# Layer-0 MLP: a third column quad moved from seven-product blocks to direct products, with unit order, prefetch, side-work timing and weight layout adjusted

A Trainium2 kernel in Tile, reviewed for correctness before it was run.

## The reference

~~~python
import jax, jax.numpy as jnp
from jax import lax
import numpy as np
D_MODEL = 1024
BATCH = 1
SEQ = 512
DEPTH = 2
N_MIXERS = 3
POOL_WINDOWS = (2, 4, 8, 16)
POOL_GROUPS = len(POOL_WINDOWS)
POOL_GROUP_DIM = D_MODEL // POOL_GROUPS
SGU_CHUNK = 128
SGU_WIDTH = D_MODEL
SGU_HEAD_DIM = 128
SGU_HEADS = SGU_WIDTH // SGU_HEAD_DIM
MLA_HEADS = 16
MLA_Q_LORA = 256
MLA_KV_LORA = 128
MLA_NOPE = 128
MLA_ROPE = 64
MLA_V = 128
ROPE_THETA = 10000.0
Q_BLOCK = 128
D_FF = 4 * D_MODEL
RMS_EPS = 1e-6
LN_EPS = 1e-5
MAX_POS_OFFSET = 4096
N_POOL_LAYERS = len(range(0, DEPTH, N_MIXERS))
N_SGU_LAYERS = len(range(1, DEPTH, N_MIXERS))
N_MLA_LAYERS = len(range(2, DEPTH, N_MIXERS))
kernel_name = 'hybrid_pool_sgu_mla_decoder'
def rmsnorm(x, g):
    xf = x.astype(jnp.float32)
    y = xf * lax.rsqrt(jnp.mean(xf * xf, axis=-1, keepdims=True) + RMS_EPS)
    return (y * g.astype(jnp.float32)).astype(x.dtype)
def layernorm(x, g, b):
    xf = x.astype(jnp.float32)
    mu = jnp.mean(xf, axis=-1, keepdims=True)
    xc = xf - mu
    var = jnp.mean(xc * xc, axis=-1, keepdims=True)
    y = xc * lax.rsqrt(var + LN_EPS)
    return (y * g.astype(jnp.float32) + b.astype(jnp.float32)).astype(x.dtype)
def modulate(h, shift, scale):
    return h * (1.0 + scale[:, None, :]) + shift[:, None, :]
def pool_mixer(h, w, scale):
    B_, S_, _ = h.shape
    hf = h.astype(jnp.float32).reshape(B_, S_, POOL_GROUPS, POOL_GROUP_DIM)
    cs = jnp.cumsum(hf, axis=1)
    cs = jnp.concatenate([jnp.zeros_like(cs[:, :1]), cs], axis=1)
    t = jnp.arange(S_, dtype=jnp.float32)
    outs = []
    for gi, win in enumerate(POOL_WINDOWS):
        csg = cs[:, :, gi]
        upper = csg[:, 1:]
        lower = jnp.concatenate([jnp.zeros_like(csg[:, :win - 1]), csg[:, :S_ - win + 1]], axis=1)
        count = jnp.minimum(t + 1.0, float(win))[None, :, None]
        outs.append((upper - lower) / count - hf[:, :, gi])
    pooled = jnp.stack(outs, axis=2).astype(h.dtype)
    y = jnp.einsum('bsgc,gcd->bsgd', pooled, w).reshape(B_, S_, D_MODEL)
    return y * scale
def sgu_mixer(h, w_in, ln_g, ln_b, w_s, b_s, w_out):
    B_, S_, _ = h.shape
    z = jax.nn.gelu(h @ w_in, approximate=False)
    u, v = jnp.split(z, 2, axis=-1)
    v = layernorm(v, ln_g, ln_b)
    nc = S_ // SGU_CHUNK
    v = v.reshape(B_, nc, SGU_CHUNK, SGU_HEADS, SGU_HEAD_DIM)
    mask = jnp.tril(jnp.ones((SGU_CHUNK, SGU_CHUNK), dtype=bool))
    ws = jnp.where(mask[None], w_s, 0)
    mixed = jnp.einsum('hts,bnshc->bnthc', ws, v) + b_s.T[None, None, :, :, None]
    gated = u * mixed.reshape(B_, S_, SGU_WIDTH)
    return gated @ w_out
def apply_rope(x, cos, sin):
    x1, x2 = jnp.split(x, 2, axis=-1)
    return jnp.concatenate([x1 * cos - x2 * sin, x2 * cos + x1 * sin], axis=-1)
def mla_mixer(h, positions, w_dq_dkv, q_norm_g, kv_norm_g, w_uq, w_ukv, w_o):
    B_, S_, _ = h.shape
    lat = h @ w_dq_dkv
    c_q, c_kv, k_rope = jnp.split(lat, [MLA_Q_LORA, MLA_Q_LORA + MLA_KV_LORA], axis=-1)
    c_q = rmsnorm(c_q, q_norm_g)
    c_kv = rmsnorm(c_kv, kv_norm_g)
    q = (c_q @ w_uq).reshape(B_, S_, MLA_HEADS, MLA_NOPE + MLA_ROPE)
    q_nope, q_rope = jnp.split(q, [MLA_NOPE], axis=-1)
    kv = (c_kv @ w_ukv).reshape(B_, S_, MLA_HEADS, MLA_NOPE + MLA_V)
    k_nope, v = jnp.split(kv, [MLA_NOPE], axis=-1)
    inv_freq = ROPE_THETA ** (-jnp.arange(0, MLA_ROPE, 2, dtype=jnp.float32) / MLA_ROPE)
    ang = positions.astype(jnp.float32)[..., None] * inv_freq
    cos, sin = jnp.cos(ang), jnp.sin(ang)
    q_rope = apply_rope(q_rope.astype(jnp.float32), cos[:, :, None], sin[:, :, None]).astype(h.dtype)
    k_rope = apply_rope(k_rope.astype(jnp.float32), cos, sin).astype(h.dtype)
    sm_scale = (MLA_NOPE + MLA_ROPE) ** -0.5
    nb = S_ // Q_BLOCK
    def to_blocks(t):
        return jnp.moveaxis(t.reshape(B_, nb, Q_BLOCK, *t.shape[2:]), 1, 0)
    k_idx = jnp.arange(S_)
    def attend_block(args):
        qn, qr, blk = args
        s = jnp.einsum('bqhd,bkhd->bhqk', qn, k_nope, preferred_element_type=jnp.float32)
        s = s + jnp.einsum('bqhr,bkr->bhqk', qr, k_rope, preferred_element_type=jnp.float32)
        q_idx = blk * Q_BLOCK + jnp.arange(Q_BLOCK)
        causal = k_idx[None, :] <= q_idx[:, None]
        s = jnp.where(causal[None, None], s * sm_scale, -1e30)
        p = jax.nn.softmax(s, axis=-1).astype(v.dtype)
        return jnp.einsum('bhqk,bkhd->bqhd', p, v)
    out = lax.map(attend_block, (to_blocks(q_nope), to_blocks(q_rope), jnp.arange(nb)))
    out = jnp.moveaxis(out, 0, 1).reshape(B_, S_, MLA_HEADS * MLA_V)
    return out @ w_o
def sq_relu_mlp(h, w1, w2):
    return jnp.square(jax.nn.relu(h @ w1)) @ w2
def setup_inputs(seed: int = 0) -> dict:
    key = jax.random.key(seed)
    ks = jax.random.split(key, 32)
    f32 = jnp.float32
    def nrm(k, shape, std):
        return jax.random.normal(k, shape, f32) * std
    def gain(k, shape):
        return 1.0 + 0.1 * jax.random.normal(k, shape, f32)
    x = jax.random.normal(ks[0], (BATCH, SEQ, D_MODEL), f32)
    c = jax.random.normal(ks[1], (BATCH, D_MODEL), f32)
    offset = jax.random.randint(ks[2], (BATCH, 1), 0, MAX_POS_OFFSET, dtype=jnp.int32)
    positions = (offset + jnp.arange(SEQ, dtype=jnp.int32)[None, :]).astype(jnp.int32)
    return {
        'x': x,
        'c': c,
        'positions': positions,
        'ada_w': nrm(ks[3], (DEPTH, D_MODEL, 6 * D_MODEL), 0.5 * D_MODEL ** -0.5),
        'ada_b': nrm(ks[4], (DEPTH, 6 * D_MODEL), 0.02),
        'norm_mix_g': gain(ks[5], (DEPTH, D_MODEL)),
        'norm_mlp_g': gain(ks[6], (DEPTH, D_MODEL)),
        'pool_w': nrm(ks[7], (N_POOL_LAYERS, POOL_GROUPS, POOL_GROUP_DIM, POOL_GROUP_DIM), POOL_GROUP_DIM ** -0.5),
        'pool_scale': gain(ks[8], (N_POOL_LAYERS, D_MODEL)),
        'sgu_w_in': nrm(ks[9], (N_SGU_LAYERS, D_MODEL, 2 * SGU_WIDTH), D_MODEL ** -0.5),
        'sgu_ln_g': gain(ks[10], (N_SGU_LAYERS, SGU_WIDTH)),
        'sgu_ln_b': nrm(ks[11], (N_SGU_LAYERS, SGU_WIDTH), 0.02),
        'sgu_w_s': nrm(ks[12], (N_SGU_LAYERS, SGU_HEADS, SGU_CHUNK, SGU_CHUNK), SGU_CHUNK ** -0.5),
        'sgu_b_s': gain(ks[13], (N_SGU_LAYERS, SGU_HEADS, SGU_CHUNK)),
        'sgu_w_out': nrm(ks[14], (N_SGU_LAYERS, SGU_WIDTH, D_MODEL), SGU_WIDTH ** -0.5),
        'mla_w_dq_dkv': nrm(ks[15], (N_MLA_LAYERS, D_MODEL, MLA_Q_LORA + MLA_KV_LORA + MLA_ROPE), D_MODEL ** -0.5),
        'mla_q_norm_g': gain(ks[16], (N_MLA_LAYERS, MLA_Q_LORA)),
        'mla_kv_norm_g': gain(ks[17], (N_MLA_LAYERS, MLA_KV_LORA)),
        'mla_w_uq': nrm(ks[18], (N_MLA_LAYERS, MLA_Q_LORA, MLA_HEADS * (MLA_NOPE + MLA_ROPE)), MLA_Q_LORA ** -0.5),
        'mla_w_ukv': nrm(ks[19], (N_MLA_LAYERS, MLA_KV_LORA, MLA_HEADS * (MLA_NOPE + MLA_V)), MLA_KV_LORA ** -0.5),
        'mla_w_o': nrm(ks[20], (N_MLA_LAYERS, MLA_HEADS * MLA_V, D_MODEL), (MLA_HEADS * MLA_V) ** -0.5),
        'mlp_w1': nrm(ks[21], (DEPTH, D_MODEL, D_FF), D_MODEL ** -0.5),
        'mlp_w2': nrm(ks[22], (DEPTH, D_FF, D_MODEL), D_FF ** -0.5),
        'final_g': gain(ks[23], (D_MODEL,)),
    }
def reference(x, c, positions, ada_w, ada_b, norm_mix_g, norm_mlp_g, pool_w, pool_scale,
              sgu_w_in, sgu_ln_g, sgu_ln_b, sgu_w_s, sgu_b_s, sgu_w_out,
              mla_w_dq_dkv, mla_q_norm_g, mla_kv_norm_g, mla_w_uq, mla_w_ukv, mla_w_o,
              mlp_w1, mlp_w2, final_g):
    c_act = jax.nn.silu(c)
    for i in range(DEPTH):
        mod = c_act @ ada_w[i] + ada_b[i]
        sh1, sc1, g1, sh2, sc2, g2 = jnp.split(mod, 6, axis=-1)
        h = modulate(rmsnorm(x, norm_mix_g[i]), sh1, sc1)
        kind, j = i % N_MIXERS, i // N_MIXERS
        if kind == 0:
            y = pool_mixer(h, pool_w[j], pool_scale[j])
        elif kind == 1:
            y = sgu_mixer(h, sgu_w_in[j], sgu_ln_g[j], sgu_ln_b[j], sgu_w_s[j], sgu_b_s[j], sgu_w_out[j])
        else:
            y = mla_mixer(h, positions, mla_w_dq_dkv[j], mla_q_norm_g[j], mla_kv_norm_g[j],
                          mla_w_uq[j], mla_w_ukv[j], mla_w_o[j])
        x = x + g1[:, None, :] * y
        h = modulate(rmsnorm(x, norm_mlp_g[i]), sh2, sc2)
        x = x + g2[:, None, :] * sq_relu_mlp(h, mlp_w1[i], mlp_w2[i])
    return rmsnorm(x, final_g)
_drawn_inputs = setup_inputs
def setup_inputs(seed=0):
    import zlib
    import numpy as np
    out = dict(_drawn_inputs(seed))
    spreads = {}
    factors = {'sgu_ln_g': 4.263, 'sgu_ln_b': 25.86, 'sgu_b_s': 2.839}
    for name, (base, spread) in spreads.items():
        noise = np.random.default_rng([zlib.crc32(name.encode()), seed]).standard_normal(out[name].shape)
        drawn = base * np.exp(spread * noise) if base else spread * noise
        out[name] = __import__('jax').numpy.asarray(drawn.astype(out[name].dtype))
    for name, factor in factors.items():
        out[name] = (out[name] * factor).astype(out[name].dtype)
    return out
~~~

## The kernel before

This version passed the check below.

Parts that the change does not touch are left out, as marked.

~~~python
from contextlib import ExitStack
import concourse.bass as bass
import concourse.tile as tile
from concourse import mybir
from concourse._compat import with_exitstack
F32 = mybir.dt.float32
F32R = mybir.dt.float32r
AF = mybir.ActivationFunctionType
ALU = mybir.AluOpType
PSUM = bass.MemoryType.PSUM
PE = mybir.EngineType.PE
P = 128
D = 1024
S = 512
KD = D // P
NT = S // P
HEADS = 8
RMS_EPS = 1e-6
LN_EPS = 1e-5
SWEEP = 7
LATE = 5
LINE = 128
SHIFT = {"o": 64, "q": 0, "g": 0}
BASE = 32
V_C, V_ADAB, V_MIX, V_MLP, V_N = 0, 8, 104, 120, 136
def c_sc(n, k):
    return 24 * n + 2 * k
def c_sh(n, k):
    return 24 * n + 2 * k + 1
def c_g(n, k):
    return 24 * n + 16 + k
LOADS = """
    x m20 ag2 m22 m21 m23 gt11 pw2 gt10 m12 m10 m13 m11 m33 ag0 m01 pw1 m02 m00 m03 m32 m30 ag3 pw0 m31
    n11 pw3 raw0 n00 n21 n01 raw1
"""
WORK = """
    cab edge sq0 rowc sq2 sq3 sq1V rms m20 m22 rowp m21 m23 gt11 fin2 bandr gm2 win2 we2 gt10 pd2 win1 m12
    pr2 win3 m10 gc1 m11 bc1 ad21 m13 gm0 ad20 sm23 fin1 m33 we1 pd1 win0 m01 sm22 m02 m00 m03 pr1 ad10
    fin0 pd0 m32 gm3 m30 we0 pr0 m31 fin3 sm10 pd3 ad11 we3 sm21 sm11 hi0 pr3 sm20 ad00 sm13 sm12 sm01
    ad01 sm02 sm03 n00 tn2 sm00 tn0 ad30 s3 ad31 n01 sm30 sm31 sm33 sm32 td2 tot td0 tn3 nf0 n21 n11 tn1
    diag td3 td1 lo0
"""
GM = [0, 2, 3]
GT = [1]
BUSY = {"rowc": 10, "gm2": 7, "win2": 3, "gm3": 2, "rb": 2, "sweep": 4}
EARLY = 2
COLUMNS = (0, 5, 8, 11, 14, 17, 20, 23, 26, 29, 32, 35, 38, 41, 44, 47, 50, 53, 56, 64, 64, 64, 64, 64)
A_PARTS = (0, 0, 1, 3, 4)
@with_exitstack
def decoder_kernel(ctx: ExitStack, tc: tile.TileContext, xtok, vecs, rows, fgrow, ada0, adag, ada1, pool_w, w1s, w1, w1f, w1b, w2, w2e, w_v, w_u, w_o, wsT, lnp, bs, out):
    nc = tc.nc
    V, A, G, T = nc.vector, nc.scalar, nc.gpsimd, nc.tensor
    ctx.enter_context(tc.manual_schedule(engines={PE}))
    big = ctx.enter_context(tc.tile_pool(name="big", bufs=1))
    w4 = ctx.enter_context(tc.tile_pool(name="w4", bufs=3))
    wts = ctx.enter_context(tc.tile_pool(name="wts", bufs=5))
    cp = ctx.enter_context(tc.tile_pool(name="cp", bufs=1))
    sm = ctx.enter_context(tc.tile_pool(name="sm", bufs=3))
    ps = ctx.enter_context(tc.tile_pool(name="ps", bufs=4, space=PSUM))
    xz = ctx.enter_context(tc.tile_pool(name="xz", bufs=4, space=PSUM))
    ALL = slice(None)
    tok = [slice(P * t, P * t + P) for t in range(NT)]
    def shift(pool, words):
        if words % LINE:
            pool.tile([P, words % LINE], F32, name="shift", tag=f"shift{len(shifts)}", bufs=1)
            shifts.append(words)
    shifts = []
    def f32(t):
        return t.bitcast(F32)
    def bank(name, pool=None):
        pool = pool or ps
        return pool.tile([P, S], F32, name=name, tag="mm" if pool is ps else "xz")
    vec = cp.tile([P, V_N], F32, name="vec")
    nc.sync.dma_start(vec, vecs)
    ones = cp.tile([P, P], F32, name="ones")
    V.memset(ones, 1.0)
    mhalf = cp.tile([P, 4], F32, name="mhalf")
    G.memset(mhalf, -0.5)
    ident = cp.tile([P, P], F32, name="ident")
    G.memset(ident, 0.0)
    G.affine_select(out=ident, in_=ident, compare_op=ALU.not_equal, fill=1.0, base=0, pattern=[[-1, P]], channel_multiplier=1)
    mods = [cp.tile([P, 48], F32, name=f"mods{i}") for i in range(2)]
    scl = [[cp.tile([P, KD], F32, name=f"scl{i}{n}") for n in range(2)] for i in range(2)]
    GAP = 16
    shift(big, BASE - GAP)
    def hparts(gap):
        t = big.tile([P, 2 * KD * S + GAP], F32R, name="hb", tag="hb")
# ... lines 88 to 90 left out
    x_ = [big.tile([P, 2, D], F32, name=f"x{h}", tag=f"x{h}") for h in range(2)]
    shift(big, GAP)
    cb = big.tile([P, D], F32, name="cb")
    gb_ = [big.tile([P, D], F32, name="gb", tag="gb")]
# ... lines 95 to 99 left out
    def mod(i, c):
        return mods[i][:, c : c + 1]
    def raw4(src):
        r = w4.tile([P, D], F32, name="raw", tag="w4")
        nc.sync.dma_start(r, src)
        return r
    def wtile(tag, dt=F32R):
        return wts.tile([P, D], dt, name=tag, tag=tag)
# ... lines 108 to 132 left out
    def mm3(o, w, m, first, last, two=None, half=None, **kw):
        (wh, wl), (mh, ml) = w, m
        if len(mh.shape) > len(o.shape):
            o = o.rearrange("p (s h) -> p s h", h=2)
            two, half = two and two // 2, half and half // 2
        for c in (slice(0, half), slice(half, None)) if half else (ALL,):
            T.matmul(o[:, c], wl, mh[:, c], start=first and not c.start, stop=False, **kw)
        T.matmul(o, wh, ml, start=False, stop=False, **kw)
        for c in (slice(0, two), slice(two, None)) if two else (ALL,):
            T.matmul(o[:, c], wh, mh[:, c], start=False, stop=last and c.stop is None, **kw)
    def finish_mods(i, b, pm):
        V.tensor_tensor(mods[i][:, 2 * b : 2 * b + 2], pm, vec[:, V_ADAB + 48 * i + 2 * b : V_ADAB + 48 * i + 2 * b + 2], ALU.add)
        n, q = divmod(b, 12)
        if q < 8:
            g0 = (V_MIX, V_MLP)[n] + 8 * i + q
            V.scalar_tensor_tensor(scl[i][n][:, q : q + 1], mod(i, 2 * b), 1.0, vec[:, g0 : g0 + 1], ALU.add, ALU.mult)
    pmv = {}
    def ada_load(src, get):
        r = get()
        nc.sync.dma_start(r, src)
        return r
    def ada_tile(i, t, r, late=False):
        b, j = divmod(t, 2)
        if j == 0:
            pmv[i, b] = sm.tile([P, 2], F32, name="pmv", tag="pmv")
# ... lines 158 to 162 left out
    def get_gb():
        return big.tile([P, D], F32, name="ada", tag="gb")
# ... lines 165 to 168 left out
    def get4():
        return w4.tile([P, D], F32, name="ada", tag="w4")
    h32, xd = [], []
    dram = ctx.enter_context(tc.tile_pool(name="dram", bufs=1, space=bass.MemoryType.DRAM))
    def spill(h, queue=G):
        xd.append(dram.tile([P, 2, D], F32, name=f"xd{h}{len(h32)}"))
        queue.dma_start(xd[h], x_[h])
    def spread_cols(cols, name):
        po = bank("pb")[0:KD, 0:P]
        T.transpose(po, cols, ident)
        r = sm.tile([KD, P], F32, name="line", tag="line", bufs=1)
        A.activation(r, po, AF.Copy)
        line = dram.tile([KD, P], F32, name=name)
        G.dma_start(line, r)
        gb_[0] = big.tile([P, D], F32, name="gb", tag="gb")
        G.dma_start(gb_[0], line.rearrange("(o k) p -> o (k p)", o=1).to_broadcast([P, D]))
    def power(v, n):
        r = sm.tile([P, n], F32, name="rr", tag=f"rr{n}")
        G.tensor_tensor(r, v, mhalf[:, 0:n], ALU.pow)
        return r
    def rsqrt(src, mul, eps, n):
        v = sm.tile([P, n], F32, name="rv", tag=f"rv{n}")
        V.tensor_scalar(v, src, mul, eps, ALU.mult, ALU.add)
        return power(v, n)
    vy = ctx.enter_context(tc.tile_pool(name="vy", bufs=1))
    def ytile(name):
        return vy.tile([P, NT, D], F32, name=name, tag="y")
# ... lines 196 to 198 left out
    with (
        tc.tile_pool(name="st", bufs=1) as st,
        tc.tile_pool(name="st2", bufs=2) as st2,
        tc.manual_schedule(engines={mybir.EngineType.DVE, mybir.EngineType.Activation, mybir.EngineType.SP}),
    ):
        row = st.tile([P, D], F32, name="row")
        for r in range(3):
            (nc.sync, nc.scalar)[r > 0].dma_start(row[32 * r : 32 * r + 1], rows[r : r + 1])
        W = P + 16
        band = st.tile([P, 2, 4, W], F32, name="band")
# ... lines 209 to 215 left out
        edge = st.tile([P, 16], F32, name="edge")
# ... lines 217 to 225 left out
        ss = cp.tile([P, NT], F32, name="ss")
        sqs = {e: st.tile([P, D], F32, name=f"sq{j}") for j, e in enumerate((V, A))}
# ... lines 228 to 233 left out
        ca = st.tile([P, KD], F32, name="ca")
        A.activation(ca, vec[:, V_C : V_C + KD], AF.Silu)
        cab = st.tile([P, KD, P], F32, name="cab")
        psb = st.tile([P, D], F32, name="psb")
        def busy(name, o, what=None):
            what = cab.rearrange("p k c -> p (k c)") if what is None else what
            n = min(256, what.shape[-1])
            for _ in range(BUSY.get(name, 0)):
                T.matmul(o[:, 0:n], ones, what[:, 0:n], start=True, stop=True)
        def spread_row(o, r, f):
# ... lines 244 to 249 left out
        bandr = st.tile([P, NT, 4, W], F32, name="bandr")
        rt = []
        def rms():
            v0 = sm.tile([P, NT], F32, name="rv4", tag="rv4")
# ... lines 254 to 261 left out
        pw = st.tile([P, KD, 256], F32, name="pw")
        def places(name):
            kind = name.rstrip("0123456789")
            if kind == "n" and int(name[1]) > 1:
                return slots[0:1]
            return [slots[(nslot[0] + j) % len(slots)] for j in range({"ag": 2, "m": 1, "gt": 1, "n": 1}.get(kind, 0))]
        def load(name):
            kind, d = name.rstrip("0123456789"), [int(c) for c in name if c.isdigit()]
            for j, (pool, tag) in enumerate(places(name)):
                r = pool.tile([P, D], F32, name="ada", tag=tag) if pool is w4 else wtile(tag, F32)
                src = {"ag": lambda g: adag[GM.index(g), j], "m": lambda g, q: ada0[4 * g + q], "gt": lambda g, q: ada0[32 + 2 * GT.index(g) + q], "n": lambda k, q: ada0[16 + 2 * k + q]}[kind]
                nc.sync.dma_start(r, src(*d))
                tiles[name, j] = r, tag, len(taken[tag])
# ... lines 275 to 284 left out
        def loads():
            def free(pool, tag):
                bufs = 3 if pool is w4 else 5
                return len(taken[tag]) < bufs or taken[tag][-bufs]
            while queue and all(free(*at) for at in places(queue[0])):
                load(queue.pop(0))
        def take(name, j=0):
# ... lines 292 to 297 left out
        b0 = st.tile([P, KD], F32, name="b0")
        pm4 = [sm.tile([P, 4], F32, name="pm4", tag=f"pm4{g}", bufs=1) for g in range(4)]
        pmg = [sm.tile([P, 2], F32, name="pmg", tag=f"pmg{g}", bufs=1) for g in range(4)]
        def m(g, j):
            column(f"m{g}{j}", pm4[g][:, j : j + 1])
        def fin(g):
            win = 2 << g
            c, k = slice(4 * g, 4 * g + 4), slice(2 * g, 2 * g + 2)
            V.tensor_tensor(mods[0][:, c], pm4[g], vec[:, V_ADAB + c.start : V_ADAB + c.stop], ALU.add)
            V.scalar_tensor_tensor(scl[0][0][:, k], mods[0][:, c.start : c.stop : 2], 1.0, vec[:, V_MIX + k.start : V_MIX + k.stop], ALU.add, ALU.mult)
            sh = mods[0][:, c.start + 1 : c.stop : 2]
            V.scalar_tensor_tensor(b0[:, k], sh, win * (1.0 / win), sh, ALU.mult, ALU.subtract)
        pgs, dgs = {}, {}
# ... lines 311 to 320 left out
        def gc(g):
            pm = pmg[g]
            dg = dgs[g] = st2.tile([P, 2, P], F32, name="dgg", tag="dgg")
            V.tensor_tensor(pm, pm, vec[:, V_ADAB + c_g(0, 2 * g) : V_ADAB + c_g(0, 2 * g) + 2], ALU.add)
            for j in range(2):
                A.activation(dg[:, j], ident, AF.Copy, scale=pm[:, j : j + 1])
# ... lines 327 to 329 left out
        def we(g):
            gp = st2.tile([P, 256], F32, name="gp", tag="gp")
# ... lines 332 to 343 left out
        def pooled(g):
            for k in (2 * g, 2 * g + 1):
                pds[k] = st2.tile([P, S], F32, name="pd", tag=f"pd{k % 2}")
# ... lines 347 to 354 left out
        ssg = st.tile([P, NT, 4], F32, name="ssg")
# ... lines 356 to 373 left out
        def n_(k, j):
            if k not in pm2:
                pm2[k] = sm.tile([P, 2], F32, name="pm2", tag="pmv")
# ... lines 377 to 383 left out
        def sweep_load(k):
            r = st2.tile([P, D], F32, name="raw", tag="raw")
# ... lines 386 to 392 left out
        s3 = sm.tile([P, NT], F32, name="s3", tag="s3", bufs=1)
        diag = st.tile([P, NT, P], F32, name="diag")
# ... lines 395 to 411 left out
        def norm_hi(k):
            t = ht[k] = st2.tile([P, S], F32, name="ht", tag="ht")
# ... lines 414 to 420 left out
        work = dict(
            rowc=lambda: spread_row(cb, 0, AF.Silu),
            rowp=lambda: spread_row(psb, 2, AF.Copy),
            cab=lambda: V.tensor_copy(cab, ca.unsqueeze(2).to_broadcast([P, KD, P])),
            sq=lambda t, on=A: squares(ss[:, t : t + 1], t, slice(0, D), on),
            sm=sums_of, rms=rms, edge=edges, bandr=bands, m=m, n=n_, nf=n_fin, fin=fin, gm=gm, gt=gt, gc=gc, bc=bc, we=we,
            win=windows, pd=pooled, pr=product, ad=add, tn=turn, td=turned, s=lambda _: sum3(), tot=tot,
            diag=spread_norms, hi=sweep_hi, lo=sweep_lo,
        )
# ... lines 430 to 437 left out
        for k in range(KD):
# ... lines 439 to 449 left out
                sweep_lo(k + 1)
            else:
                norm_lo(k)
            norm_32(k)
            (xh, xl), (wh, wl) = apart(H(k, ALL)), wk[k][1:]
            fs = [slice(P * f, P * f + P) for f in range(SWEEP)]
            for f in range(EARLY):
                o = sweep[f].rearrange("p (s h) -> p s h", h=2)
                T.matmul(o, wl[:, fs[f]], xh, start=(k == 0), stop=False)
                T.matmul(o, wh[:, fs[f]], xh, start=False, stop=False)
            for f in range(EARLY):
                o = sweep[f].rearrange("p (s h) -> p s h", h=2)
                T.matmul(o, wh[:, fs[f]], xl, start=False, stop=(k == KD - 1))
            for f in range(EARLY, SWEEP):
                mm3(sweep[f], ((wh[:, fs[f]], wl[:, fs[f]])), (xh, xl), k == 0, k == KD - 1)
        first_column = [ada_load(ada1[0], get_gb)]
        for h in range(2):
            spill(h, nc.scalar)
    ORDER = (1, 5, 6, 3, 7, 2, 4)
    ORDER2 = (1, 2, 5, 6, 3, 7, 4)
    IN_X = (1, 6, 7, 4)
    CHAIN = {5: (0, 1), 6: (1, 1), 4: (1, 0)}
    def parts(o, a):
        A.activation(o[0], a, AF.Copy)
        V.tensor_tensor(o[1], a, f32(o[0]), ALU.subtract)
    FROM = (2, 2)
    def mlp(i, first, extra, last, ending):
        with (
            tc.tile_pool(name="gq", bufs=3) as gq,
            tc.tile_pool(name="su", bufs=1) as su,
            tc.tile_pool(name="pad0", bufs=1) as pad0,
            tc.tile_pool(name="op", bufs=2) as op,
            tc.tile_pool(name="pad1", bufs=1) as pad1,
            tc.tile_pool(name="w2p", bufs=3) as w2p,
            tc.tile_pool(name="hx", bufs=1) as hx,
        ):
            shift(pad0, SHIFT["o"])
            shift(pad1, SHIFT["q"] - SHIFT["o"])
            g, y_ = {}, []
            def y(t, dh):
                if not y_:
                    y_.append(ytile("y"))
                return y_[0][:, t, S * dh : S * dh + S]
            def square(t):
                A.activation(t, t, AF.Square)
            def new_g(c, j):
                g[c, j] = gq.tile([P, 4, S], F32, name="g", tag="g")
            def put(f, po):
                c, q = divmod(f, 8)
                j, p = divmod(q, 4)
                if p == 0:
# ... lines 501 to 506 left out
            def f_prep(u):
                c, f = u
                return split(raw4(w1[8 * c + f] if i == 0 else w1f[8 * c + f]))
            def f_run(u, w):
                c, f = u
                po = bank("po")
                wv = w[0].rearrange("p (k c) -> p k c", k=KD), w[1].rearrange("p (k c) -> p k c", k=KD)
                for k in range(KD):
                    half = S // 2 if i == 0 and (c, f, k) == (0, SWEEP, 0) else None
                    mm3(po, cut(wv, ALL, k), apart(H(k, ALL)), k == 0, k == KD - 1, half=half)
                put(8 * c + f, po)
            sums_a = {}
            def a_parts(step):
                def a(r, j):
                    return xf[:, 4 * j : 4 * j + 4, 256 * r : 256 * r + 256]
                def operand(pool, tag):
                    o = pool.tile([P, 2, 4, 256], F32R, name="as", tag=tag)
                    return o[:, 0], o[:, 1]
                if step == 0:
                    first, half = slice(0, 256), slice(256, 512)
                    sums_a.update({1: H(slice(0, 4), first), 2: H(slice(4, 8), first), 4: H(slice(4, 8), half)})
# ... lines 528 to 533 left out
                    return
                m = (5, 6, 3, 7)[step - 1]
                if m == 5:
                    shift(hx, LINE - GAP)
# ... lines 538 to 540 left out
            def a_sums(step):
                def a(r, j):
                    return h32[0][:, 4 * j : 4 * j + 4, 256 * r : 256 * r + 256]
                def operand(pool, tag):
                    t = pool.tile([P, 2, 4, 256], F32R, name="as", tag=tag)
# ... lines 546 to 548 left out
                first, half = slice(0, 256), slice(256, 512)
                if step == 0:
                    sums_a.update({1: H(slice(0, 4), first), 2: H(slice(4, 8), first), 4: H(slice(4, 8), half)})
                    shift(hx, LINE - GAP)
                    minus(a(1, 1), a(1, 0), a(1, 1))
                    m, o = 5, operand(hx, "hx")
                elif step == 1:
                    minus(a(1, 1), a(1, 1), a(0, 0))
                    m, o = 6, operand(big, "x0")
                elif step == 2:
                    minus(a(0, 0), a(0, 0), a(1, 0))
                    V.tensor_tensor(a(1, 1), a(1, 1), a(0, 1), ALU.add)
# ... lines 561 to 563 left out
                parts(o, a(0, 0) if m == 7 else a(1, 1))
                sums_a[m] = o
            blks = {}
            def quad_at(c, j):
                return 2 * c + j - FROM[i] + i * (8 - FROM[0])
            def blk(c, j, r, n):
                if (c, j, r, n) not in blks:
                    blks[c, j, r, n] = raw4(w1b[quad_at(c, j), r, n])
                return blks[c, j, r, n]
            def s_prep(u):
                c, j, m = u
                def b(r, n):
                    return blk(c, j, r, n)
                def add(o, r, n):
                    G.dma_start(o, w1b[quad_at(c, j), r, n], accum_op=ALU.add)
                t = b(0, 0)
                if m in (5, 6):
                    V.tensor_tensor(t, t, b(*CHAIN[m]), ALU.add)
                if m == 5:
                    add(b(0, 1), 1, 1)
                wb = b(1, 1) if m == 3 else b(1, 0) if m == 2 else b(0, 1) if m == 7 else t
                w = split(wb)
                if m == 6:
                    add(t, *CHAIN[4])
                nxt = (c, j + 1) if j == 0 else (c + 1, 0)
                if (i, c, j) == (0, 1, 0):
                    more = {1: [(c, j, 1, 0), (c, j, 0, 1)], 2: [(c, j, 1, 1)], 3: [(*nxt, 0, 0)], 7: [(*nxt, 0, 1)], 4: [(*nxt, 1, 1)]}.get(m, [])
                else:
                    more = {1: [(c, j, 0, 1)], 5: [(c, j, 1, 1)], 3: [(c, j, 1, 0)], 7: [(*nxt, 0, 0)], 2: [(*nxt, 0, 1)], 4: [(*nxt, 1, 1)]}.get(m, [])
                for at in more:
                    if at[0] < 4:
                        blk(*at)
                return w
            XS, ZS = [], []
            def s_run(u, w):
                c, j, m = u
                banks = XS if m in IN_X else ZS
                start, stop = m in (1, 5, 2), m in (4, 3, 2)
                if m == 1:
                    new_g(c, j)
                if start:
                    banks[:] = [bank("po")]
                po = banks[0].rearrange("p (a t) -> p a t", a=2)
                wv = w[0].rearrange("p (k c) -> p k c", k=4), w[1].rearrange("p (k c) -> p k c", k=4)
                for f in range(2):
                    for k in range(4):
                        mm3(po[:, f], cut(wv, ALL, k, slice(P * f, P * f + P)), apart(cut(sums_a[m], ALL, k)), start and f + k == 0, stop and f + k == 4, skip_group_check=True)
                def block(r, n):
                    return g[c, j][:, 2 * n : 2 * n + 2, 256 * r : 256 * r + 256]
                r, n = {1: (0, 0), 2: (0, 0), 6: (0, 1), 3: (0, 1), 5: (1, 1), 7: (1, 1), 4: (1, 0)}[m]
                t, po = in_row(block(r, n)), in_turn(po)
                if m in (1, 6, 5):
                    A.activation(t, po, AF.Copy)
                    return
# ... lines 618 to 626 left out
            def b_of(c, r, n, chain=False):
                kw = dict(name="bt", tag="bt", bufs=1) if chain else dict(name="b", tag="b", bufs=2)
                t = w2p.tile([P, 4, S], F32, **kw)
# ... lines 630 to 633 left out
            def p_prep(u):
                c, m = u
                B = held
                def s_tile(name):
                    return su.tile([P, 4, 2, P], F32, name=name, tag=name)
# ... lines 639 to 666 left out
                oh = op.tile([P, 4, 2, P], F32R, name="oh", tag="oh")
                ol = op.tile([P, 4, 2, P], F32R, name="ol", tag="ol")
                parts((oh, ol), a)
                w = [split(wb[:, 2 * q : 2 * q + 2].rearrange("p a b -> p (a b)")) for q in range(2)]
                nxt = {1: 5, 5: 6, 6: 4}.get(m)
                if nxt:
                    b_add(wb, c, *CHAIN[nxt])
                return (oh, ol), w
            narrow = [False]
            XB, ZB = {}, {}
            TAKES = {1: (0, 0), 5: (1, 1), 6: (0, 1), 3: (0, 1), 7: (1, 1), 2: (0, 0), 4: (1, 0)}
# ... lines 678 to 682 left out
            def p_run(u, ready):
# ... lines 684 to 691 left out
                for p in range(4):
                    wv = pairs(w[p // 2], p % 2)
                    for hf in halves:
                        two = S // 2 if narrow[0] and p == 3 and hf else None
                        mm3(banks[hf], cut(o, ALL, p, hf), wv, start and p == 0, stop and p == 3, two, skip_group_check=True)
                minus = m in (6, 7)
                for hf in halves:
# ... lines 699 to 707 left out
            def q_prep(u):
# ... lines 709 to 713 left out
                if t < 2:
                    oh = op.tile([P, KD, P], F32R, name="qh", tag="oh")
                    ol = op.tile([P, KD, P], F32R, name="ql", tag="ol")
                else:
                    o = w2p.tile([P, 2, KD, P], F32R, name="qo", tag="b", bufs=2)
                    oh, ol = o[:, 0], o[:, 1]
                for j in range(2):
                    k = slice(4 * j, 4 * j + 4)
                    parts((oh[:, k], ol[:, k]), g[3, j][:, :, tok[t]])
                kept[t] = oh, ol
                return kept[t]
            kept = {}
            def q_run(u, o):
                dh, t = u
                end = (i, dh, t) == (1, 1, NT - 1)
                n = 256 if end else S
                if end:
                    fold(t, dh)
                for c in range(0, S, n):
                    po = bank("pm", xz)
                    for k in range(KD):
                        w = cut(pairs(wq[dh][k // 2], k % 2), ALL, slice(c // 2, (c + n) // 2))
                        two = S // 2 if narrow[0] and k == KD - 1 and n == S else None
                        mm3(po[:, 0:n], cut(o, ALL, k), w, k == 0, k == KD - 1, two)
                    last(t, S * dh + c, n, po[:, 0:n], None if end else y(t, dh))
                if dh and t == 2:
                    ending()
            done = first(put)
            units = [("f", (0, f)) for f in range(done, 8)]
            for c in range(3):
                early = i == 0 and c == 0
                fs = [("s", (c + 1, j, m)) for j in range(2) for m in (ORDER2 if early and j == 0 else ORDER)]
                lead, step = (3, (0, 3, 2, 2, 2, 2, 0)) if early else (2, (1, 2, 3, 2, 2, 2, 0))
                units += fs[0:lead]
                fs = fs[lead:]
                for m, n in zip(ORDER2, step):
                    units.append(("p", (c, m)))
                    units += fs[0:n]
                    fs = fs[n:]
            units += [("q", (dh, t)) for dh in range(2) for t in range(NT)]
            prep = {"f": f_prep, "s": s_prep, "p": p_prep, "q": q_prep}
            run = {"f": f_run, "s": s_run, "p": p_run, "q": q_run}
            def items(kind, u):
                return {"f": 1, "s": 1, "p": 2, "q": 4 if u[1] == 0 else 0}[kind]
            def ahead(n):
                m, s = n + 1, items(*units[n])
                while m < len(units) and m < n + 5:
                    s += items(*units[m])
                    if s > 5 and m > n + 1:
                        break
                    m += 1
                return m
            ready = {}
            extra, at = list(extra), 0
            for n, (kind, u) in enumerate(units):
                for m in range(n, ahead(n)):
                    if m not in ready:
                        ready[m] = prep[units[m][0]](units[m][1])
                while at < len(extra) and extra[at][0] <= n:
                    extra[at][1]()
                    at += 1
                if i == 0:
                    for step in range(5):
                        if A_PARTS[step] == n:
                            a_parts(step)
                narrow[:] = [units[n + 1 : n + 2] and (units[n + 1][0] in "sf" or i and units[n + 1] == ("q", (1, NT - 1)))]
                run[kind](u, ready[n])
                if i and kind == "f":
                    a_sums(u[1] - 4)
                if u == (3, 1, 4):
                    reload()
    sums = {}
    def gated(t, c0, n, src, y=None):
        tmp = sm.tile([P, S], F32, name="tmp", tag="tmp")[:, 0:n]
# ... lines 788 to 792 left out
        if t not in sums:
            sums[t] = sm.tile([P, 4], F32, name="sums", tag=f"sums{t}", bufs=1), []
# ... lines 795 to 803 left out
    def normed(hf, i, n):
        xs = []
        for r in range(2):
            t = w4.tile([P, D], F32, name="xs", tag="w4")
# ... lines 808 to 810 left out
        for k in range(0, KD, 2):
# ... lines 812 to 815 left out
            tt = h32[0][:, k : k + 2, c] if h32 else sm.tile([P, 2, 256], F32, name="tt", tag="tmp")
# ... lines 817 to 820 left out
                else:
                    V.tensor_scalar(tt[:, q], px[:, 0:256], a, b, ALU.mult, ALU.add)
            parts(H(slice(k, k + 2), c), tt)
    def reload():
        for h in range(2):
            x_[h] = big.tile([P, 2, D], F32, name=f"x{h}", tag=f"x{h}")
            G.dma_start(x_[h], xd[h])
        xd.clear()
        if h32:
            load_fg()
    def first0(put):
        for f in range(SWEEP):
            put(f, sweep[f])
        return SWEEP
    def column_at(q):
        return (0, 40 + q) if q < 8 else (1, q - 8)
    def modulation(q, get):
        return lambda: ada_tile(*column_at(q), ada_load(ada1[q], get))
    def modulation_late(q, n, get, wait=4):
        r = []
        return [(n, lambda: r.append(ada_load(ada1[q], get))), (n + wait, lambda: ada_tile(*column_at(q), r[0], True))]
    def ending0():
        h_[0] = hparts(0)
        normed(0, 1, 0)
    ex = [(0, lambda: ada_tile(*column_at(0), first_column[0]))]
    for q in range(1, 19):
        ex += modulation_late(q, COLUMNS[q], get_gb, min(4, COLUMNS[q + 1] - COLUMNS[q]))
    ex += [(59, lambda: spread_cols(mods[0][:, c_g(1, 0) : c_g(1, 0) + KD], "gain0"))]
    ex += [(n, modulation(q, get4)) for q, n in enumerate(COLUMNS) if q >= 19]
    mlp(0, first0, ex, gated, ending0)
    def blocks(src):
        w = [split(raw4(src[q].rearrange("p a b -> p (a b)"))) for q in range(4)]
        return lambda k: pairs(w[k // 2], k % 2)
    with (
        tc.tile_pool(name="lp", bufs=1) as lp,
        tc.tile_pool(name="up", bufs=8) as up,
        tc.tile_pool(name="gp", bufs=8) as gp,
        tc.tile_pool(name="ur", bufs=2) as ur,
    ):
        v4 = ytile("v")
        vt = [v4[:, t].rearrange("p (a b) -> p a b", a=2) for t in range(NT)]
        lnt = lp.tile([P, 2, D], F32, name="lnt")
        wb = lp.tile([P, 2, HEADS, P], F32, name="wsbs")
        nc.sync.dma_start(lnt, lnp.rearrange("(o a b) -> o a b", o=1, a=2).to_broadcast([P, 2, D]))
        nc.sync.dma_start(wb[:, 0], wsT)
        nc.sync.dma_start(wb[:, 1], bs.rearrange("(o a b) -> o a b", o=1, a=HEADS).to_broadcast([P, HEADS, P]))
        G.affine_select(
            out=wb[:, 0], in_=wb[:, 0], compare_op=ALU.is_ge, fill=0.0, base=0, pattern=[[0, HEADS], [1, P]], channel_multiplier=-1
        )
        for ch in range(2):
            wv = blocks(w_v[ch])
            for hf in range(2):
                ts = (2 * hf, 2 * hf + 1)
                pos = {t: bank("po", xz) for t in ts}
                for k in range(KD):
                    for t in ts:
                        mm3(pos[t], H(k, tok[t]), wv(k), k == 0, k == KD - 1)
                    if k == LATE and (ch, hf) == (0, 0):
                        normed(1, 1, 0)
                for t in ts:
                    A.activation(vt[t][:, ch], pos[t], AF.Gelu)
        for t in range(NT):
            v = vt[t]
            stt = sm.tile([P, 2, V.BN_STATS_DIM], F32, name="stt", tag="stt")
            for ch in range(2):
                V.bn_stats(stt[:, ch, :], v[:, ch])
            ag = sm.tile([P, V.BN_AGGR_DIM], F32, name="ag", tag="ag")
# ... lines 888 to 892 left out
        u, gt, wu = {}, {}, {}
        ex = [modulation(q, get4) for q in range(24, 32)]
        ex += [lambda: spread_cols(mods[1][:, c_g(0, 0) : c_g(0, 0) + KD], "gainm")]
        ex += [modulation(q, get4) for q in range(32, 36)]
        def do_u(n):
            for q in range(n, min(n + 3, KD)):
                if q not in wu:
                    r = ur.tile([P, D], F32, name="ur", tag="ur")
# ... lines 901 to 906 left out
            u[n] = up.tile([P, S], F32, name="u", tag="u")
            A.activation(in_row(u[n]), in_turn(po), AF.Gelu)
            for _ in range(3):
                if ex:
                    ex.pop(0)()
        def do_mix(hd):
            po = bank("po", xz)
# ... lines 914 to 919 left out
            h = gp.tile([P, S], F32R, name="gth", tag="gth")
            l = gp.tile([P, S], F32R, name="gtl", tag="gtl")
# ... lines 922 to 924 left out
        for op in "u0 u1 u2 u3 m0 u4 m1 m2 u5 m3 m4 u6 m5 u7 m6 m7".split():
            (do_u if op[0] == "u" else do_mix)(int(op[1]))
        ex += [modulation(q, get4) for q in range(36, 48)]
        h_[0] = hparts(GAP)
        h32.append(featurewise("h32"))
        for dh in range(2):
            wo = blocks(w_o[dh])
            early = 6 if dh == 0 else KD
            pos = {}
            for t, ks in ((0, range(early)), (1, range(early)), (0, range(early, KD)), (1, range(early, KD)), (2, range(KD)), (3, range(KD))):
                if t not in pos:
                    pos[t] = bank("po", xz)
                for k in ks:
                    mm3(pos[t], cut(gt[k], ALL, tok[t]), wo(k), k == 0, k == KD - 1)
                if KD - 1 in ks:
                    gated(t, S * dh, S, pos[t])
                    for _ in range(2):
                        if ex:
                            ex.pop(0)()
                    if dh == 1 and t == 2:
                        normed(0, 1, 1)
                        spill(0)
    def first1(put):
# ... lines 948 to 951 left out
        for hf in range(2):
            c = slice(256 * hf, 256 * hf + 256)
            for f in range(n):
                for k in range(KD):
                    mm3(pos[f][:, c], cut(wf[f], ALL, k), apart(H(k, c)), k == 0, k == KD - 1)
                if f == n - 2 and hf == 0:
                    normed(1, 1, 1)
                    spill(1)
# ... lines 960 to 963 left out
    def load_fg():
        fgb.append(w4.tile([P, D], F32, name="fgb", tag="w4"))
        nc.sync.dma_start(fgb[0], fgrow.rearrange("(o a) -> o a", o=1).to_broadcast([P, D]))
    def last1(t, c0, n, src, y):
# ... lines 968 to 979 left out
        else:
# ... lines 981 to 985 left out
            nc.sync.dma_start(out[t, :, 1], X(t)[:, S:D])
    ex = [x for q in range(8) for x in modulation_late(48 + q, 8 + 5 * q, late_gb if q == 0 else get_gb)]
    ex += [(58, lambda: spread_cols(mods[1][:, c_g(1, 0) : c_g(1, 0) + KD], "gain1"))]
    mlp(1, first1, ex, last1, lambda: None)
def _ada_columns():
    tiles = []
# ... lines 992 to 997 left out
def _lay_out(inp):
    import numpy as np
    def f(name):
        return np.asarray(inp[name], dtype=np.float32)
    def cols(v):
        return v.reshape(-1, P).T
    def fmajor(w, ct):
        return w.reshape(KD, P, -1, ct).transpose(2, 1, 0, 3).reshape(-1, P, KD * ct)
    def halves(w):
        return w.reshape(4, 2, P, 2, S // 2, 2).transpose(3, 0, 2, 5, 1, 4).reshape(2, 4, P, 2, S)
    order = _ada_columns()
    d = {}
    d["xtok"] = f("x")[0].reshape(NT, P, D)
    adab = f("ada_b").reshape(2, 48, P)[:, order]
    d["vecs"] = np.concatenate([cols(v) for v in (f("c"), adab, f("norm_mix_g"), f("norm_mlp_g"))], axis=1)
    d["rows"] = np.stack([f("c")[0], adab[0, 16:24].reshape(-1), f("pool_scale")[0]])
    d["fgrow"] = f("final_g")
    aw = f("ada_w").reshape(2, D, 48, P)[:, :, order]
    v0 = aw[0].transpose(1, 2, 0)
    d["ada0"] = np.concatenate([v0[0:16], v0[24:40]] + [v0[16 + 2 * g : 18 + 2 * g] for g in GT])
    d["adag"] = aw[0][:, 16:24].reshape(2, 4, P, 4, 256).transpose(3, 0, 2, 1, 4)[GM]
    d["ada1"] = np.concatenate([v0[40:48], aw[1].transpose(1, 2, 0)])
    d["pool_w"] = f("pool_w")[0].reshape(8, P, 256).transpose(1, 0, 2)
    w1 = f("mlp_w1")
    d["w1s"] = w1[0].reshape(KD, P, -1)[:, :, 0 : P * SWEEP]
    d["w1"] = fmajor(w1[0][:, : 2 * S], P)
    d["w1f"] = fmajor(w1[1][:, :D], P)
    w1b = np.concatenate([w1[0][:, 2 * S :], w1[1][:, D:]], axis=1)
    d["w1b"] = w1b.reshape(2, 4, P, 12, 2, 256).transpose(3, 0, 4, 2, 1, 5).reshape(12, 2, 2, P, D)
    w2 = f("mlp_w2").reshape(2, 4, 2, 2, 2, P, 2, S // 2, 2)
    d["w2"] = w2[:, 0:3].transpose(0, 1, 2, 6, 5, 3, 8, 4, 7).reshape(2, 3, 2, 2, P, 4, S)
    d["w2e"] = np.stack([halves(w[3 * D :]) for w in f("mlp_w2")])
    win = f("sgu_w_in")[0]
    d["w_v"] = halves(win[:, D:])
    d["w_u"] = fmajor(win[:, :D], P)
    d["w_o"] = halves(f("sgu_w_out")[0])
    d["wsT"] = f("sgu_w_s")[0].transpose(2, 0, 1)
    d["lnp"] = np.concatenate([f("sgu_ln_g")[0], f("sgu_ln_b")[0]])
    d["bs"] = f("sgu_b_s")[0].reshape(-1)
    return {k: np.ascontiguousarray(v) for k, v in d.items()}
def kernel(**inputs):
    import concourse.bacc as _bacc
    from concourse.bass_utils import run_bass_kernel_spmd as _run
    nc = _bacc.Bacc("TRN2", target_bir_lowering=False, num_devices=1, dynamic_dma_scratch_size=8192)
    arrays, args = {}, []
    for name, a in _lay_out(inputs).items():
        arrays[f"in_{name}"] = a
        args.append(nc.dram_tensor(f"in_{name}", a.shape, mybir.dt.from_np(a.dtype), kind="ExternalInput").ap())
    args.append(nc.dram_tensor("out_0", (4, P, 2, S), F32, kind="ExternalOutput").ap())
    with tile.TileContext(nc) as tc:
        decoder_kernel(tc, *args)
    r = _run(nc, [arrays], core_ids=[0])
    o = r.results[0]["out_0"]
    return o.reshape(1, S, D)
~~~

## The change

The first MLP layer now computes three of its eight 512-column quads of `w1` by plain three-term products instead of two, so the Winograd-style sums of the activations are not needed so early. Quad (1, 0) becomes four `f` units, interleaved with the first `p` units. Its special prefetch order is dropped, and `w1`, `w1b` and `quad_at` are re-cut to 12 direct tiles and 11 block quads. The layer now has fewer units, so the modulation columns, the gain broadcast and the `a_parts` steps move to new unit numbers.

~~~diff
--- before.py
+++ after.py
@@ -43,10 +43,10 @@
 GM = [0, 2, 3]
 GT = [1]
 BUSY = {"rowc": 10, "gm2": 7, "win2": 3, "gm3": 2, "rb": 2, "sweep": 4}
 EARLY = 2
-COLUMNS = (0, 5, 8, 11, 14, 17, 20, 23, 26, 29, 32, 35, 38, 41, 44, 47, 50, 53, 56, 64, 64, 64, 64, 64)
-A_PARTS = (0, 0, 1, 3, 4)
+COLUMNS = (0, 4, 5, 6, 7, 8, 10, 12, 14, 17, 20, 23, 26, 29, 32, 36, 40, 44, 48, 52, 61, 61, 61, 61)
+A_PARTS = (0, 0, 1, 2, 3)
 @with_exitstack
 def decoder_kernel(ctx: ExitStack, tc: tile.TileContext, xtok, vecs, rows, fgrow, ada0, adag, ada1, pool_w, w1s, w1, w1f, w1b, w2, w2e, w_v, w_u, w_o, wsT, lnp, bs, out):
     nc = tc.nc
     V, A, G, T = nc.vector, nc.scalar, nc.gpsimd, nc.tensor
@@ -471,9 +471,9 @@
     CHAIN = {5: (0, 1), 6: (1, 1), 4: (1, 0)}
     def parts(o, a):
         A.activation(o[0], a, AF.Copy)
         V.tensor_tensor(o[1], a, f32(o[0]), ALU.subtract)
-    FROM = (2, 2)
+    FROM = (3, 2)
     def mlp(i, first, extra, last, ending):
         with (
             tc.tile_pool(name="gq", bufs=3) as gq,
             tc.tile_pool(name="su", bufs=1) as su,
@@ -585,12 +585,9 @@
                 w = split(wb)
                 if m == 6:
                     add(t, *CHAIN[4])
                 nxt = (c, j + 1) if j == 0 else (c + 1, 0)
-                if (i, c, j) == (0, 1, 0):
-                    more = {1: [(c, j, 1, 0), (c, j, 0, 1)], 2: [(c, j, 1, 1)], 3: [(*nxt, 0, 0)], 7: [(*nxt, 0, 1)], 4: [(*nxt, 1, 1)]}.get(m, [])
-                else:
-                    more = {1: [(c, j, 0, 1)], 5: [(c, j, 1, 1)], 3: [(c, j, 1, 0)], 7: [(*nxt, 0, 0)], 2: [(*nxt, 0, 1)], 4: [(*nxt, 1, 1)]}.get(m, [])
+                more = {1: [(c, j, 0, 1)], 5: [(c, j, 1, 1)], 3: [(c, j, 1, 0)], 7: [(*nxt, 0, 0)], 2: [(*nxt, 0, 1)], 4: [(*nxt, 1, 1)]}.get(m, [])
                 for at in more:
                     if at[0] < 4:
                         blk(*at)
                 return w
@@ -741,10 +738,15 @@
             done = first(put)
             units = [("f", (0, f)) for f in range(done, 8)]
             for c in range(3):
                 early = i == 0 and c == 0
-                fs = [("s", (c + 1, j, m)) for j in range(2) for m in (ORDER2 if early and j == 0 else ORDER)]
-                lead, step = (3, (0, 3, 2, 2, 2, 2, 0)) if early else (2, (1, 2, 3, 2, 2, 2, 0))
+                fs = []
+                for j in range(2):
+                    if 2 * c + 2 + j < FROM[i]:
+                        fs += [("f", (c + 1, 4 * j + f)) for f in range(4)]
+                    else:
+                        fs += [("s", (c + 1, j, m)) for m in ORDER]
+                lead, step = (1, (1, 1, 1, 2, 2, 2, 0)) if early else (2, (1, 2, 3, 2, 2, 2, 0))
                 units += fs[0:lead]
                 fs = fs[lead:]
                 for m, n in zip(ORDER2, step):
                     units.append(("p", (c, m)))
@@ -842,12 +844,12 @@
     def ending0():
         h_[0] = hparts(0)
         normed(0, 1, 0)
     ex = [(0, lambda: ada_tile(*column_at(0), first_column[0]))]
-    for q in range(1, 19):
+    for q in range(1, 20):
         ex += modulation_late(q, COLUMNS[q], get_gb, min(4, COLUMNS[q + 1] - COLUMNS[q]))
-    ex += [(59, lambda: spread_cols(mods[0][:, c_g(1, 0) : c_g(1, 0) + KD], "gain0"))]
-    ex += [(n, modulation(q, get4)) for q, n in enumerate(COLUMNS) if q >= 19]
+    ex += [(56, lambda: spread_cols(mods[0][:, c_g(1, 0) : c_g(1, 0) + KD], "gain0"))]
+    ex += [(n, modulation(q, get4)) for q, n in enumerate(COLUMNS) if q >= 20]
     mlp(0, first0, ex, gated, ending0)
     def blocks(src):
         w = [split(raw4(src[q].rearrange("p a b -> p (a b)"))) for q in range(4)]
         return lambda k: pairs(w[k // 2], k % 2)
@@ -1019,12 +1021,12 @@
     d["ada1"] = np.concatenate([v0[40:48], aw[1].transpose(1, 2, 0)])
     d["pool_w"] = f("pool_w")[0].reshape(8, P, 256).transpose(1, 0, 2)
     w1 = f("mlp_w1")
     d["w1s"] = w1[0].reshape(KD, P, -1)[:, :, 0 : P * SWEEP]
-    d["w1"] = fmajor(w1[0][:, : 2 * S], P)
+    d["w1"] = fmajor(w1[0][:, : 3 * S], P)
     d["w1f"] = fmajor(w1[1][:, :D], P)
-    w1b = np.concatenate([w1[0][:, 2 * S :], w1[1][:, D:]], axis=1)
-    d["w1b"] = w1b.reshape(2, 4, P, 12, 2, 256).transpose(3, 0, 4, 2, 1, 5).reshape(12, 2, 2, P, D)
+    w1b = np.concatenate([w1[0][:, 3 * S :], w1[1][:, D:]], axis=1)
+    d["w1b"] = w1b.reshape(2, 4, P, 11, 2, 256).transpose(3, 0, 4, 2, 1, 5).reshape(11, 2, 2, P, D)
     w2 = f("mlp_w2").reshape(2, 4, 2, 2, 2, P, 2, S // 2, 2)
     d["w2"] = w2[:, 0:3].transpose(0, 1, 2, 6, 5, 3, 8, 4, 7).reshape(2, 3, 2, 2, P, 4, S)
     d["w2e"] = np.stack([halves(w[3 * D :]) for w in f("mlp_w2")])
     win = f("sgu_w_in")[0]
~~~

## The check

The check is the build for the chip, then a run in the instruction-level simulator with its race detector on. The run must end, and the outputs must be finite and agree with the reference within bounds. The ways it can end:

A. it passes
B. a data race: two accesses to the same memory (SBUF, PSUM or DRAM) that nothing orders, a PSUM bank conflict among them
C. a semaphore race: a wait that different increments can meet, or an increment or clear that is not ordered with a wait and can change what the wait sees
D. deadlock or hang: instructions wait on each other for ever, whether the build finds the cycle, the simulator stops, or the run times out
E. NaN or inf turns up in an output or on the way
F. wrong values: finite, but they differ from the reference by more than the check allows
G. a read of memory that was never written or still holds another tile's data, or an access out of bounds
H. the build refuses the kernel: no space, an operand or instruction that the hardware rules do not allow, or a check of the builder such as low-precision accumulation
I. the chip stops the program with an error

## The review, before the run

**Least trusted: the unit list for the early chunk.** For `i == 0, c == 0` the loop builds `fs` with `FROM[0] = 3`.
- j = 0: `2*0 + 2 + 0 = 2 < 3`, so four `f` units, (1, 0) to (1, 3).
- j = 1: `3 < 3` is false, so seven `s` units in `ORDER = (1, 5, 6, 3, 7, 2, 4)`.

That makes 11 entries. They are handed out by `lead, step = (1, (1, 1, 1, 2, 2, 2, 0))`, which is 1 + 9 = 10. Nothing after the loop appends what is left in `fs`.

The old early case gave 3 + 11 = 14 for 14 entries. The unchanged other case gives 2 + 12 = 14 for 14. Only the new tuple falls short, and the entry lost is the last one, `("s", (1, 1, 4))`.

The other constants show that 11 were meant. The first `q` unit should be 1 + 18 + 21 + 21 = 61, and `COLUMNS` ends in 61. With the loss it is 60.

**What the lost unit would have written.** In `s_run`, m = 4 maps to `(r, n) = (1, 0)`, that is `g[1, 1][:, 0:2, 256:512]`. No other m maps to that block: 1 and 2 write (0, 0), 6 and 3 write (0, 1), 5 and 7 write (1, 1). The block is therefore never written, 2 KiB in each partition.

**Who reads it.** The `p` units of c = 1 form their activation operands from both `g[1, j]` tiles over both token halves. The operand lines are not shown, but any complete product over chunk 1 must take the second token half of `g[1, 1]`.

**What the bytes hold.** `gq` has `bufs=3`. `g[0,0]`, `g[0,1]` and `g[1,0]` fill it, so `g[1,1]` is the fourth tile and takes a used slot. The unwritten quarter still belongs to an earlier `g` tile. The simulator refuses such a read before any output exists to compare.

**PSUM after the loss.** The X bank of (1, 1) never receives its `stop`. Reads in mid-group already happen after m = 1 and 6, and these matmuls pass `skip_group_check=True`. The Trainium skill's PSUM page says the last-matmul flag has no effect on hardware, and the bank's next user starts with `start`. A report of the open group is less likely.

**Checked and sound:**
- Layout: `w1` has 1536/128 = 12 tiles, and `8*c + f` reaches 11. `w1b` has 2560 + 3072 = 5632 = 11 × 512 columns.
- `quad_at`: layer 0 uses 2c + j − 3, giving 0 to 4. Layer 1 uses 2c + j − 2 + 5, giving 5 to 10. No overlap and no overrun.
- `put(8 + f, po)` gives c = 1, j = 0, p = f, so `new_g(1, 0)` is called once and all four rows are filled.
- Layer 1: `2c + 2 + j < 2` never holds, so its unit list is unchanged.
- `w4` has three slots. The chain (0,0), (0,1), (1,1), then (1,0) takes each slot after a `split`. Block (2,0,1,1), which the lost unit would have prefetched, is loaded by m = 5 of (2, 0).
- `g[1,1]` is first needed after `p(0,6)`, later than before, so the `gq` rotation is no tighter.
- `extra` is in order: q = 19 loads at 52 and finishes at 56, before the gain broadcast at 56. That broadcast needs columns q = 0 to 7, done by unit 14.

**Second doubt.** `a_parts` step 4 now runs at unit 3, while `f` units at 3, 5 and 7 still read `H`. If the unshown operand for m = 7 lived in the free quarter of `H`, those products would be wrong. The refused read would probably still be reported first.

Chances: A 4%, B 1%, C 1%, D 4%, E 6%, F 8%, G 71%, H 4%, I 1%.

Forecast: G.

## The result

The version read memory that it had not written, or went out of bounds.

~~~text
RuntimeError: Attempt to read data for sbuf tensor g_1358 (id: 214) accessed memory that's potentially conflicting with
  - g_919 (line 496, id: 138)
~~~

## Why

**The fault.** The early chunk of layer 0 hands out fewer units than it builds. With `FROM = (3, 2)`, `i == 0` and `c == 0`, the test `if 2 * c + 2 + j < FROM[i]:` gives four `f` units for j = 0 (2 < 3). For j = 1 (3 < 3 is false) it gives seven `s` units in the order `ORDER = (1, 5, 6, 3, 7, 2, 4)`. `fs` then has 11 entries.

The line `lead, step = (1, (1, 1, 1, 2, 2, 2, 0)) if early else (2, (1, 2, 3, 2, 2, 2, 0))` takes 1 + 9 = 10 of them. The next pass sets `fs` to a new list, so the last entry, `("s", (1, 1, 4))`, never reaches `units`. The earlier version took 3 + 11 = 14 of 14, and the other arm still takes 2 + 12 = 14 of 14.

**From the lost unit to the message.** In `s_run` only m = 4 maps to `(1, 0)`, which is `g[1, 1][:, 0:2, 256:512]`. No other unit writes that block in the printed lines.

The pool is `tc.tile_pool(name="gq", bufs=3)`. `g[0, 0]`, `g[0, 1]` and `g[1, 0]` take the three slots, so `g[1, 1]` takes one that an earlier `g` tile used. Its missing quarter still belongs to that tile. The first read of it is refused: "Attempt to read data for sbuf tensor g_1358 (id: 214) accessed memory that's potentially conflicting with" an older `g_919`.

Counting back from the marker "lines 501 to 506 left out", line 496 is `g[c, j] = gq.tile([P, 4, S], F32, name="g", tag="g")`. The older tile was therefore made there, and no other printed tile is named `g`.

**The rest of the change.** These parts agree with three direct quads and do not cause the refusal:
- the new widths of `w1` and `w1b`;
- the one prefetch table that remains;
- `COLUMNS`, whose last value 61 equals 1 + 18 + 21 + 21, the first `q` unit if all 11 entries are placed. As written it is 60. The old value, 64, equals 1 + 21 + 21 + 21 in the same way.

**Smallest repair, not run.** No repair is shown. Making the early tuple `(1, 1, 1, 2, 2, 3, 0)` places all 11 entries. It restores the missing write, so it cures the fault rather than quieting the check.

The place matters. With this tuple the lost unit is number 17 and `("p", (1, 1))` is number 21. At n = 17, `ahead` sums 1 + 2 + 1 + 1 = 5 and breaks at unit 21. The preparation of unit 21 comes at n = 19, after the write.

Turning the final 0 into 1, or appending the rest of `fs` after the loop, would make the lost unit number 18. There `ahead(18)` sums 1 + 1 + 1 + 2 = 5 and returns 22, so unit 21 is prepared before `run[kind]` of unit 18. That is a hazard if product 1 reads the block, which the printed lines do not show.

**Not settled.** The message does not name the reading instruction, and the operand lines of `p_prep` are left out. That `g_1358` is `g[1, 1]` of layer 0 follows from the unit count; the tool does not say it. Which earlier tile `g_919` is remains open. Nothing shown tells whether the repaired version meets the other checks, the new `A_PARTS` timing included.

## On a chip

On a chip this would do harm: the second-layer products of chunk 1 would take whatever the slot held, most likely activations of an earlier quad, and the output would be wrong with no error. This rests on the code, which never writes the block; no chip run is shown, and no skill page speaks of a guard against such a read.

## The review in hindsight

The review was right in both letter and cause. The deciding step was to add up what the distribution tuple takes and set it against the length of the new list: "That makes 11 entries. They are handed out by `lead, step = (1, (1, 1, 1, 2, 2, 2, 0))`, which is 1 + 9 = 10." It ran the same sum on the old arm and the untouched arm, which showed that only the new tuple falls short.

The value 61 in `COLUMNS` then served as independent evidence that 11 units were meant.

The choice of G over E or F came from the simulator's refusal of such a read before any output exists to compare. With `bufs=3`, `g[1, 1]` is the fourth tile, so its unwritten quarter is another tile's memory and not fresh. The message, which names two `g` tiles, agrees with that. The review marked the unshown `p` operand lines as unshown and argued from what a complete product must read.

## What to carry to other kernels

When a hand-written schedule deals out a list by a tuple of counts, add the counts and compare them with the length of the list in every arm, above all when the change alters how many items a stage has. A leftover that nothing appends is work that is never issued; here that was a missing write, and it appeared later at a read of that tile. If the pool rotates, ask whether the unwritten part lies in a fresh slot or in a used one: here it was a used one, and the read was refused as another tile's data.
